# A change to a kernel

A Trainium2 kernel in raw Bass for eight cores. Each change is traced through the code before it is run; then its result is given, and at the end why.

## The inputs

From the reference program:

~~~python
D_MODEL = 1024
BATCH = 4
SEQ = 4096
DEPTH = 1
CHUNK = 64
LEFT_CHUNKS = 8
BAND = (LEFT_CHUNKS + 1) * CHUNK
D_MIX = D_MODEL
D_ATTN = D_MIX // 2
HEAD_DIM = 64
N_HEADS = D_ATTN // HEAD_DIM
D_CONV = D_MIX - D_ATTN
CONV_GROUPS = 8
CONV_WIDTH = 31
MAX_REL = 128
D_FF = 2816
D_IN = 3 * D_ATTN + 2 * D_CONV
EPS = 1e-6
NEG_INF = -1e30
kernel_name = "hymba_conformer_chunk_attn_conv_block"
def setup_inputs(seed: int = 0) -> dict:
    key = jax.random.key(seed)
    ks = jax.random.split(key, 20)
    L = DEPTH
    f32 = jnp.float32
    def normal(k, shape, scale):
        return jax.random.normal(k, shape, f32) * scale
    def gain(k, shape):
        return 1.0 + 0.02 * jax.random.normal(k, shape, f32)
    return {
        "x": jax.random.normal(ks[0], (BATCH, SEQ, D_MODEL), f32),
        "ffn1_norm": gain(ks[1], (L, D_MODEL)),
        "ffn1_gate": normal(ks[2], (L, D_MODEL, D_FF), D_MODEL ** -0.5),
        "ffn1_up": normal(ks[3], (L, D_MODEL, D_FF), D_MODEL ** -0.5),
        "ffn1_down": normal(ks[4], (L, D_FF, D_MODEL), D_FF ** -0.5),
        "mix_norm": gain(ks[5], (L, D_MODEL)),
        "w_in": normal(ks[6], (L, D_MODEL, D_IN), D_MODEL ** -0.5),
        "rel_bias": normal(ks[7], (L, 2 * MAX_REL + 1, N_HEADS), 0.1),
        "dw_kernel": normal(ks[8], (L, CONV_WIDTH, D_CONV), CONV_WIDTH ** -0.5),
        "dw_bias": normal(ks[9], (L, D_CONV), 0.02),
        "conv_ln_g": gain(ks[10], (L, D_CONV)),
        "conv_ln_b": normal(ks[11], (L, D_CONV), 0.02),
        "w_out": normal(ks[12], (L, D_MIX, D_MODEL), D_MIX ** -0.5),
        "ffn2_norm": gain(ks[13], (L, D_MODEL)),
        "ffn2_gate": normal(ks[14], (L, D_MODEL, D_FF), D_MODEL ** -0.5),
        "ffn2_up": normal(ks[15], (L, D_MODEL, D_FF), D_MODEL ** -0.5),
        "ffn2_down": normal(ks[16], (L, D_FF, D_MODEL), D_FF ** -0.5),
        "final_norm": gain(ks[17], (D_MODEL,)),
    }
~~~

## The kernel

This version passes the check below. Parts that the changes do not touch are left out, as marked.

~~~python
import numpy as np
from contextlib import ExitStack
import concourse.bass as bass
import concourse.mybir as mybir
from concourse.bass_utils import run_bass_kernel_spmd
F32 = mybir.dt.float32
BF16 = mybir.dt.bfloat16
AF = mybir.ActivationFunctionType
ALU = mybir.AluOpType
D = 1024
DFF = 2816
EPS = 1e-6
HALF = [(0, 12), (12, 10)]
CS_GAIN = 0
CS_DWB = 32
CS_LNG = 48
CS_LNB = 64
CS_RB = 80
CS_HV = 88
CS_N = 96
CC_S = 0
CC_I = 576
CC_N = 608
FB = [[(0, 1, 2), (1, 2)], [(3, 4), (3, 4)]]
OWN = [(1, 2), (3, 4)]
XS = [0, 1, 2, 0, 1]
HS = [0, 1, 2, 0, 2]
KS = [0, 1, 2, 0, 1]
STEPS = [
# ... lines 30 to 35 left out
FACTOR = [(0, 128, 256), (0, 256, 128), None, (256, 512, 128), (0, 384, 0)]
BEYOND = [(448,), (), (64, 448), (192,), ()]
def blk(b):
    return (b - 1) % 2
# ... lines 40 to 43 left out
    def scores(upto):
        nonlocal nq
        while nq < min(upto, 40):
            out.append(("qk",) + steps[nq])
            nq += 1
    def norm(e):
        b, j, s = steps[e]
        out.append(("nl", b, j))
        out.append(("at", b, j))
# ... lines 53 to 71 left out
def make_plan():
    P = []
    def gu(f, b, pc, f2):
        P.append(("gu", f, b, pc, f2))
        P.append(("gs", f, b, pc, f2))
        P.append(("gm", f, b, pc, f2))
    def sq(w, b, *kcs):
        P.extend(("sq", w, b, k) for k in kcs)
    def st(w, b, *kcs):
        P.extend(("st", w, b, k) for k in kcs)
    def rs(w, b):
        P.append(("rs", w, b))
    def ap(w, b, *kcs):
        P.extend(("ap", w, b, k) for k in kcs)
    def ffn(sb, f):
        bs = FB[sb][f]
        if sb == 0 and f == 0:
            sq(0, 1, 0, 1, 2, 3)
            gu(0, 0, 0, 0)
            st(0, 1, 0, 1, 2, 3)
            sq(0, 1, 4, 5, 6, 7)
            gu(0, 0, 0, 1)
            st(0, 1, 4, 5, 6, 7)
            rs(0, 1)
            ap(0, 1, *range(8))
            for f2 in range(2):
                gu(0, 1, 0, f2)
            for b in (0, 1):
                for f2 in range(2):
                    gu(0, b, 1, f2)
            k = 0
            for b in (0, 1):
                for f2 in range(2):
                    if k < 8:
                        sq(0, 2, k, k + 1, k + 2, k + 3)
                    gu(0, b, 2, f2)
# ... lines 108 to 156 left out
        for hf, (f0, nf) in enumerate(HALF):
# ... lines 158 to 167 left out
    def dn(f, b, hf, dg, dm2):
        P.append(("dn", f, b, hf, dg, dm2))
        P.append(("rr", f, b, hf, dg, dm2))
# ... lines 171 to 187 left out
    def last_down(sb, f, bs):
        nw = 1 if f == 0 else 3
        P.append(("tl",))
        for dm2 in range(2):
            for b in bs:
                dn(f, b, 1, 0, dm2)
        for bi, b in enumerate(bs):
            a = bs[bi - 1] if bi > 0 else None
            for i in range(6):
                if a is not None and i == 0:
                    sq(nw, a, 6, 7)
                sq(nw, b, i)
                dn(f, b, 1, 1 + i // 2, i % 2)
                if a is not None and i == 0:
                    st(nw, a, 6, 7)
                    rs(nw, a)
                st(nw, b, i)
                if a is not None and 1 <= i <= 4:
                    ap(nw, a, 2 * i - 2, 2 * i - 1)
                    if i == 4 and nw == 3:
                        P.append(("so", a))
    def last_norm(w, b):
        sq(w, b, 6, 7)
        st(w, b, 6, 7)
        rs(w, b)
        ap(w, b, *range(8))
        P.append(("so", b))
    def uc(b, c):
        P.extend([("uc", b, c), ("us", b, c), ("um", b, c)])
    def mix(sb):
# ... lines 218 to 305 left out
    def conv(sb, n):
        P.extend([("cv", sb, n), ("ce", sb, n), ("cb", sb, n)])
        if n + 5 < 16:
            P.append(("tb", sb, n + 5))
        if n >= 2:
            P.append(("cx", sb, n - 2))
    P.append(("tl",))
    sq(0, 0, 0)
    for k in range(8):
        if k < 7:
            sq(0, 0, k + 1)
        st(0, 0, k)
    rs(0, 0)
    ap(0, 0, *range(8))
    ffn(0, 0)
    mix(0)
    ffn(0, 1)
    last_norm(3, 2)
    ffn(1, 0)
    mix(1)
    ffn(1, 1)
    last_norm(3, 4)
    return P
PLAN = make_plan()
def sb_of(b):
    return 0 if b < 3 else 1
def build_nc():
    nc = bass.Bass("TRN2", target_bir_lowering=False)
    def din(name, shape):
        return nc.dram_tensor(name, list(shape), F32, kind="ExternalInput").ap()
    xin_d = din("xin", [5, 128, 4096])
# ... lines 337 to 344 left out
    gmv_d = [[nc.dram_tensor("gmv%d%d" % (sb, i), [128, 4, 528], BF16).ap() for i in range(2)] for sb in range(2)]
    cmv_d = [nc.dram_tensor("cmv%d" % sb, [128, 4, 1024], BF16).ap() for sb in range(2)]
    yout_d = nc.dram_tensor("yout", [4, 128, 4096], F32, kind="ExternalOutput").ap()
    with ExitStack() as es:
        def sb_t(name, shape, dt):
            return es.enter_context(nc.sbuf_tensor(name, list(shape), dt))
        def sem(name):
            return es.enter_context(nc.semaphore(name))
        xres = sb_t("xres", [128, 3, 8, 512], F32)
        gur = sb_t("gur", [128, 3, 4096], BF16)
        dr = sb_t("dr", [128, 6144], BF16)
        kT = sb_t("kT", [128, 3, 4, 512], BF16)
        V = sb_t("V", [128, 3, 4, 4, 192], BF16)
# ... lines 358 to 361 left out
        E = sb_t("E", [128, 8, 384], BF16)
        sq = sb_t("sq", [128, 4, 512], BF16)
        rstd = sb_t("rstd", [128, 2, 512], F32)
        cs = sb_t("cs_sb", [128, CS_N], F32)
        onesS = sb_t("onesS", [128, 128], BF16)
        ones5 = sb_t("ones5", [128, 128], BF16)
        hb = sb_t("hb", [128, 3, 8, 512], BF16)
# ... lines 369 to 371 left out
        sp2 = [es.enter_context(nc.psum_tensor("psS%d" % i, [128, 2, 512], F32)) for i in range(2)]
        pso = [es.enter_context(nc.psum_tensor("psO%d" % i, [128, 512], F32)) for i in range(4)]
        ps = [sp2[0][:, 0, :], sp2[0][:, 1, :], sp2[1][:, 0, :], sp2[1][:, 1, :]] + [t[:, :] for t in pso]
        def carve(off, nbytes, dt):
            a = scr[:, off // 4:(off + nbytes) // 4]
            return a if dt is F32 else a.bitcast(dt)
        AT = carve(0, 36864, BF16).rearrange("p (b f t) -> p b f t", b=3, f=12)
# ... lines 379 to 384 left out
        rr = carve(33024, 4096, F32).rearrange("p (i t) -> p i t", i=2)
# ... lines 386 to 388 left out
        mean_sb = tmp[:, 0, 0:256]
        var_sb = tmp[:, 0, 256:512]
        ocp = tmp[:, 1, :]
        s_cs = sem("s_cs")
        s_cc = sem("s_cc")
        s_bias = sem("s_bias")
        s_x = [[sem("s_x%d%s" % (i, p)) for p in "ab"] for i in range(3)]
        s_o = [[sem("s_o%d%s" % (i, p)) for p in "ab"] for i in range(3)]
        s_gu = [sem("s_gu%d" % i) for i in range(3)]
        s_d = [sem("s_d%d" % i) for i in range(3)]
        s_gp = [sem("s_gp%d" % i) for i in range(2)]
        s_gw = [sem("s_gw%d" % i) for i in range(2)]
        s_co = sem("s_co")
        s_cw = sem("s_cw")
        s_f = [sem("s_f%d" % i) for i in range(4)]
        st_mm = sem("st_mm")
        pr_mm = sem("pr_mm")
        dn_mm = sem("dn_mm")
        pj_mm = sem("pj_mm")
        qk_mm = sem("qk_mm")
        pv_mm = sem("pv_mm")
# ... lines 410 to 412 left out
        a_sq = sem("a_sq")
        a_ln = sem("a_ln")
        a_rs = sem("a_rs")
# ... lines 416 to 426 left out
        v_set = sem("v_set")
        v_ap = sem("v_ap")
        v_pr = sem("v_pr")
        v_rr = sem("v_rr")
# ... lines 431 to 441 left out
        v_ls = sem("v_ls")
        v_lx = sem("v_lx")
        v_wr = sem("v_wr")
        N = {}
        count = {}
        for it in PLAN:
            kind = {"uc": "gu", "us": "silu", "gs": "silu", "um": "gm"}.get(it[0], it[0])
            if kind == "wo":
                if 3 in it[3]:
                    N[("wo", it[1], it[2])] = count.get("wo", 0)
                    count["wo"] = count.get("wo", 0) + 1
                continue
            key = it
# ... lines 455 to 462 left out
                kind = "pea" if it[-1] % 2 == 0 else "pev"
                N[key + ("by",)] = kind
            N[key] = count.get(kind, 0)
            count[kind] = count.get(kind, 0) + 1
        def norm_n(w, b):
            return N["rs", w, b]
        def evac(h, key):
            key = ("pe",) + key
            h.wait_ge(a_pj if N[key + ("by",)] == "pea" else v_pj, N[key] + 1)
        GU_LOADS = []
        D_LOADS = []
        GU_FREE = []
        D_FREE = []
# ... lines 476 to 488 left out
        GU_SB = 29
        def gu_at(sb, f, pc):
            return GU_SB * sb + 18 * f + pc
        def gu_wait(h, p):
            h.wait_ge(s_gu[p % 3], 16 * (p // 3 + 1))
        def d_wait(h, p):
            h.wait_ge(s_d[p % 3], 16 * (p // 3 + 1))
        def d_buf(p):
            if p % 3 == 2:
                return gP[:, :, :, :].rearrange("p q c t -> p (q c t)")[:, 0:3072]
            return dr[:, (p % 3) * 3072:(p % 3 + 1) * 3072]
        def values(slot, tt):
            return V[:, slot, tt, :, :].rearrange("p j (x d) -> p j x d", x=3)[:, :, 0:3:2, :]
        def key_tile(b, m):
            return (KS[b - 1], m + 4) if m < 0 else (KS[b], m)
        def pe(h):
            seen = set()
            def first(*key):
                new = key not in seen
                seen.add(key)
                return new
            h.wait_ge(v_set, 1)
            for it in PLAN:
                kind = it[0]
                if kind == "st":
                    w, b, kc = it[1:]
                    i = norm_n(w, b)
                    bank = 6 + i % 2
                    if kc == 0:
                        if w == 2 and b in (1, 3):
                            h.wait_ge(v_wr, N["wr", b, 7] + 1)
                        elif i >= 2:
                            h.wait_ge(a_ln, i - 1)
                    h.wait_ge(a_sq, N["sq", w, b, kc] + 1)
                    h.matmul(ps[bank], lhsT=onesS[:, :], rhs=sq[:, N["sq", w, b, kc] % 4, :], start=(kc == 0),
                             stop=(kc == 7)).then_inc(st_mm, 1)
                elif kind == "gu":
                    f, b, pc, f2 = it[1:]
                    sb = sb_of(b)
                    u = N[it]
                    p = gu_at(sb, f, pc)
                    wv = gur[:, p % 3, :].rearrange("p (u k c) -> p u k c", u=2, k=8)
                    if first("gl", p):
                        gu_wait(h, p)
                    if u >= 2:
                        h.wait_ge(v_pr, u - 1)
                    if f == 1 and b == OWN[sb][0] and pc == 0:
                        h.wait_ge(v_wr, N["wr", OWN[sb][1], 5 + 2 * f2] + 1)
                    new = first("gu", f, b)
                    i = norm_n(0 if f == 0 else 2, b)
                    for half in range(2):
                        for kc in range(8):
                            if new and half == 0:
                                h.wait_ge(v_ap, 8 * i + kc + 1)
                            mm = h.matmul(ps[2 * (u % 2) + half], lhsT=wv[:, half, kc, f2 * 128:(f2 + 1) * 128],
                                          rhs=hb[:, HS[b], kc, :], start=(kc == 0), stop=(kc == 7))
                        mm.then_inc(pr_mm, 1)
                elif kind == "dn":
                    f, b, hf, dg, dm2 = it[1:]
# ... lines 548 to 552 left out
                    if first("dl", p):
                        d_wait(h, p)
                    if first("dn", f, b, hf):
                        h.wait_ge(v_pr, N["gu", f, b, (f0 + nf) // 2 - 1, 1] + 1)
                    if f == 1 and hf == 0 and dg == 0 and dm2 == 0:
                        h.wait_ge(v_oc, N["oc", OWN[sb][1], 3] + 1)
                        h.wait_ge(a_nl, 2 * (N["nl", OWN[sb][1], 3] + 1))
                    if w >= 2:
                        h.wait_ge(v_rr, w - 1)
                    a = FB[sb][f].index(b)
                    for fl in range(nf):
                        mm = h.matmul(ps[4 + w % 2], lhsT=wv[:, fl, dm2 * 128:(dm2 + 1) * 128],
                                      rhs=AT[:, a, fl, :], start=(fl == 0), stop=(fl == nf - 1))
                    mm.then_inc(dn_mm, 1)
                elif kind == "uc":
                    b, c = it[1:]
                    sb = sb_of(b)
                    u = N[it]
                    p = gu_at(sb, 0, 11 + c // 2)
                    wv = gur[:, p % 3, :].rearrange("p (k c) -> p k c", k=8)
                    if first("gl", p):
                        gu_wait(h, p)
                    h.wait_ge(v_pr, u - 1)
                    new = first("uc", b)
                    c0 = 448 if b == 0 else 0
                    for ab in range(2):
                        col = ((c % 2) * 2 + ab) * 128
                        for kc in range(8):
                            if new and ab == 0:
                                h.wait_ge(v_ap, 8 * norm_n(1, b) + kc + 1)
                            mm = h.matmul(ps[2 * (u % 2) + ab][:, 0:512 - c0], lhsT=wv[:, kc, col:col + 128],
                                          rhs=hb[:, HS[b], kc, c0:512], start=(kc == 0), stop=(kc == 7))
                        mm.then_inc(pr_mm, 1)
                elif kind == "pj":
                    b, which, j, bank, part = it[1:]
# ... lines 588 to 674 left out
                elif kind == "wo":
# ... lines 676 to 699 left out
                            rhs = coC[sb][:, :, kc - 4, blk(b) * 128:(blk(b) + 1) * 128].rearrange(
                                "p h (k t) -> p k h t", k=8)
                        mm = h.matmul(ps[bank], lhsT=wv[:, kc, (d % 4) * 128:(d % 4 + 1) * 128], rhs=rhs,
                                      start=(kc == 4), stop=(kc == 3))
                    if kcs[-1] == 3:
                        mm.then_inc(wo_mm, 1)
        PJ_USED = {}
        used = {}
        for it in PLAN:
            if it[0] == "pj" and it[5] == 0:
                PJ_USED[N[it[:4]]] = used.get(it[4])
                used[it[4]] = it[1:4]
        DN_BEFORE = [N["rr", 0, 0, 1, 3, 1] + 1, N["rr", 0, 4, 1, 3, 1] + 1]
        def act(h):
            h.wait_ge(s_cs, 16)
            h.wait_ge(v_set, 1)
            tl = 0
            for it in PLAN:
                kind = it[0]
                if kind == "tl":
                    if tl:
                        h.wait_ge(a_tl, tl)
                    tl += 1
                    h.activation(out=tiny[:, 1:2], in_=tiny[:, 0:1], func=AF.Ln).then_inc(a_tl, 1)
                elif kind == "ts":
                    h.wait_ge(a_tl, tl)
                    tl += 1
                    h.activation(out=tiny[:, 1:2], in_=tiny[:, 0:1], func=AF.Silu).then_inc(a_tl, 1)
                elif kind == "sq":
                    w, b, kc = it[1:]
                    q = N[it]
                    if w == 0:
                        h.wait_ge(s_x[XS[b]][kc // 4], 16 * (sb_of(b) + 1))
                    elif w == 2:
                        h.wait_ge(v_wr, N["wr", b, kc] + 1)
                    else:
                        h.wait_ge(v_rr, N["rr", w // 2, b, 1, kc // 2, kc % 2] + 1)
                    if q >= 4:
                        h.wait_ge(st_mm, q - 3)
                    h.activation(out=sq[:, q % 4, :], in_=xres[:, XS[b], kc, :], func=AF.Square).then_inc(a_sq, 1)
                elif kind == "rs":
                    w, b = it[1:]
                    i = norm_n(w, b)
                    rt = rstd[:, i % 2, :]
                    h.wait_ge(st_mm, N["st", w, b, 7] + 1)
                    if i >= 2:
                        h.wait_ge(v_ap, 8 * (i - 1))
                    h.activation(out=rt, in_=ps[6 + i % 2], func=AF.Ln, bias=EPS).then_inc(a_ln, 1)
                    h.wait_ge(a_ln, i + 1)
                    h.activation(out=rt, in_=rt, func=AF.Exp, scale=-0.5).then_inc(a_rs, 1)
                elif kind == "gs":
                    f, b, pc, f2 = it[1:]
                    u = N[it]
                    h.wait_ge(pr_mm, 2 * u + 1)
                    if u >= 2:
                        h.wait_ge(v_pr, u - 1)
                    h.activation(out=tmp[:, u % 2, :], in_=ps[2 * (u % 2)], func=AF.Silu).then_inc(a_pr, 1)
                elif kind == "us":
                    b, c = it[1:]
# ... lines 759 to 787 left out
                elif kind == "nl":
# ... lines 789 to 794 left out
                    h.wait_ge(a_nl, 2 * (a + 1))
                    h.activation(out=rr[:, a % 2, :], in_=rr[:, a % 2, :], func=AF.Exp, scale=-1.0).then_inc(a_nr, 1)
                elif kind == "lr":
                    sb = it[1]
                    h.wait_ge(v_lm, 4 * (sb + 1))
                    h.activation(out=var_sb, in_=var_sb, func=AF.Ln, bias=EPS).then_inc(a_lv, 1)
                    h.wait_ge(a_lv, sb + 1)
                    h.activation(out=var_sb, in_=var_sb, func=AF.Exp, scale=-0.5).then_inc(a_lr, 1)
                elif kind == "cb":
                    sb, n = it[1:]
                    k = N[it]
                    h.wait_ge(v_ce, k + 1)
                    if k >= 4:
                        h.wait_ge(cx_mm, k - 3)
                    h.copy(out=cb2[:, n % 4, 0, :], in_=acc[sb][:, n, :]).then_inc(a_cb, 1)
                    h.activation(out=cb2[:, n % 4, 1, :], in_=acc[sb][:, n, :], func=AF.Square).then_inc(a_cb, 1)
                elif kind == "lc":
                    sb, c = it[1:]
                    h.wait_ge(v_lx, 4 * sb + c + 1)
                    for q in range(4):
                        n = 4 * c + q
                        h.activation(out=coP[:, q, c, :], in_=acc[sb][:, n, :], func=AF.Silu,
                                     bias=cs[:, CS_LNB + n:CS_LNB + n + 1],
                                     scale=cs[:, CS_LNG + n:CS_LNG + n + 1]).then_inc(a_lc, 1)
        PJ_BANK = {it[1:4]: it[4] for it in PLAN if it[0] == "pj"}
        def dve(h):
            h.memset(V[:, 1:3, :, :, 64:128], 1.0)
            h.memset(ones5[:, :], 0.0)
            h.memset(tiny[:, :], 1.0)
            h.memset(onesS[:, :], 1.0 / 1024).then_inc(v_set, 1)
            h.wait_ge(v_set, 1)
            for p in range(4):
                h.memset(ones5[p * 32:(p + 1) * 32, p * 32:(p + 1) * 32], 1.0 / 512)
            h.wait_ge(s_cs, 16)
            h.tensor_copy(out=V[:, 0, :, :, 64:128].rearrange("p a j d -> p (a j) d"),
                          in_=cs[:, CS_HV:CS_HV + 1].unsqueeze(2).broadcast_to([128, 16, 64]))
            for it in PLAN:
                kind = it[0]
                if kind == "ap":
                    w, b, kc = it[1:]
                    i = norm_n(w, b)
                    if kc == 0:
                        h.wait_ge(a_rs, i + 1)
                    gain = cs[:, CS_GAIN + w * 8 + kc:CS_GAIN + w * 8 + kc + 1]
                    xc = xres[:, XS[b], kc, :]
                    dst = xc if w == 3 else hb[:, HS[b], kc, :]
                    h.scalar_tensor_tensor(out=dst, in0=xc, scalar=gain, in1=rstd[:, i % 2, :],
                                           op0=ALU.mult, op1=ALU.mult).then_inc(v_ap, 1)
                elif kind == "gm":
                    f, b, pc, f2 = it[1:]
                    u = N[it]
                    h.wait_ge(pr_mm, 2 * u + 2)
                    h.wait_ge(a_pr, u + 1)
                    ft = pc * 2 + f2 - (12 if pc >= 6 else 0)
                    h.tensor_tensor(out=AT[:, FB[sb_of(b)][f].index(b), ft, :], in0=ps[2 * (u % 2) + 1],
                                    in1=tmp[:, u % 2, :], op=ALU.mult).then_inc(v_pr, 1)
                elif kind == "rr":
                    f, b, hf, dg, dm2 = it[1:]
                    w = N[it]
                    xo = xres[:, XS[b], dg * 2 + dm2, :]
                    h.wait_ge(dn_mm, w + 1)
                    h.scalar_tensor_tensor(out=xo, in0=ps[4 + w % 2], scalar=0.5, in1=xo,
                                           op0=ALU.mult, op1=ALU.add).then_inc(v_rr, 1)
                elif kind == "um":
                    b, c = it[1:]
                    u = N[it]
                    h.wait_ge(a_pr, u + 1)
                    pa = ps[2 * (u % 2)]
                    if b == 0:
                        h.tensor_tensor(out=g[:, :, c, 0:8],
                                        in0=pa[:, 0:64].rearrange("p (h t) -> p h t", h=4)[:, :, 8:16],
                                        in1=tmp[:, u % 2, 0:64].rearrange("p (h t) -> p h t", h=4)[:, :, 8:16],
                                        op=ALU.mult).then_inc(v_pr, 1)
                    else:
                        t0 = 8 + blk(b) * 128
                        h.tensor_tensor(out=g[:, :, c, t0:t0 + 128].rearrange("p h (k t) -> p k h t", k=8),
                                        in0=pa.rearrange("p (k h t) -> p k h t", k=8, h=4),
                                        in1=tmp[:, u % 2, :].rearrange("p (k h t) -> p k h t", k=8, h=4),
                                        op=ALU.mult).then_inc(v_pr, 1)
                elif kind == "hs":
                    h.wait_ge(v_pr, N["um", 2, 3] + 1)
                    h.tensor_copy(out=gH[:, :, :, :], in_=g[:, :, :, 256:264]).then_inc(v_hs, 1)
                elif kind == "hc":
# ... lines 878 to 972 left out
                elif kind == "lx":
# ... lines 974 to 977 left out
                    h.tensor_tensor(out=a, in0=a, in1=var_sb.unsqueeze(1).broadcast_to([128, 4, 256]),
                                    op=ALU.mult).then_inc(v_lx, 1)
                elif kind == "wr":
                    b, d, bank = it[1:]
                    xo = xres[:, XS[b], d, :]
                    h.wait_ge(wo_mm, N["wo", b, d] + 1)
                    h.tensor_tensor(out=xo, in0=ps[bank], in1=xo, op=ALU.add).then_inc(v_wr, 1)
        def pool(h):
            gi, di = 0, 0
            def gu_load(p):
                if p >= 3:
                    h.wait_ge(*GU_FREE[p - 3])
                if p % GU_SB == 14:
                    h.wait_ge(s_gp[0], 64 * (p // GU_SB + 1))
                if p % GU_SB == 15:
                    h.wait_ge(s_gp[1], 64 * (p // GU_SB + 1))
                h.dma_start(out=gur[:, p % 3, :], in_=GU_LOADS[p]).then_inc(s_gu[p % 3], 16)
            def d_load(p):
                src, cols = D_LOADS[p]
                if p >= 3:
                    h.wait_ge(*D_FREE[p - 3])
                if p in (8, 24):
                    h.wait_ge(cv_mm, 16 * (p // 16 + 1))
                h.dma_start(out=d_buf(p)[:, 0:cols], in_=src).then_inc(s_d[p % 3], 16)
            def gu_loads(n):
                nonlocal gi
                for _ in range(n):
                    if gi < 2 * GU_SB:
                        gu_load(gi)
                        gi += 1
            def d_loads(n):
                nonlocal di
                for _ in range(n):
                    if di < len(D_LOADS):
                        d_load(di)
                        di += 1
            h.wait_ge(s_x[0][0], 16)
            gu_loads(1)
            h.wait_ge(s_x[1][0], 16)
            gu_loads(2)
            h.dma_start(out=cbf[:, :], in_=cc_d).then_inc(s_cc, 16)
            d_loads(3)
            for sb in range(2):
                for f in range(2):
                    gu_loads(2)
                    if sb == 1 and f == 0:
# ... lines 1024 to 1027 left out
                    d_loads(1)
                    if f == 0:
                        gu_loads(5)
                        d_loads(3)
                        gu_loads(2)
        def sp(h):
            def load(b):
                for p in range(2):
                    h.dma_start(out=xres[:, XS[b], 4 * p:4 * p + 4, :].rearrange("p k t -> p (k t)"),
                                in_=xin_d[b, :, 2048 * p:2048 * (p + 1)]).then_inc(s_x[XS[b]][p], 16)
            h.dma_start(out=cs[:, :], in_=cs_d).then_inc(s_cs, 16)
            load(0)
            h.wait_ge(s_gu[0], 16)
            load(1)
            h.wait_ge(s_gu[1], 16)
            load(2)
            h.wait_ge(s_gu[2], 16)
            h.dma_start(out=stage.rearrange("p h t -> p (h t)"), in_=bias_d).then_inc(s_bias, 16)
            for it in PLAN:
                kind = it[0]
                if kind == "mv":
                    sb, i = it[1:]
                    h.wait_ge(v_pr, N["um", OWN[sb][1], 2 * i + 1] + 1)
                    if sb == 0:
                        h.wait_ge(v_pr, N["um", 0, 2 * i + 1] + 1)
                    else:
                        h.wait_ge(v_hs, 2)
# ... lines 1055 to 1063 left out
                elif kind == "co":
                    sb = it[1]
                    h.wait_ge(a_lc, 16 * (sb + 1))
                    h.dma_start(out=cmv_d[sb], in_=coP.rearrange("p q c t -> p q (c t)")).then_inc(s_cw, 16)
                    h.wait_ge(s_cw, 16 * (sb + 1))
                    for q in range(4):
                        h.dma_start(out=coC[sb][q * 32:(q + 1) * 32, :, :, :].rearrange("p h c t -> p h (c t)"),
                                    in_=cmv_d[sb][:, q, :].rearrange("(h m) t -> m h t", h=4)).then_inc(s_co, 16)
                    if sb == 0:
                        load(3)
                elif kind == "so":
                    b = it[1]
                    i = norm_n(3, b)
                    parts = 4 if b == 4 else 2
                    m = 8 // parts
                    for p in range(parts):
                        h.wait_ge(v_ap, 8 * i + m * (p + 1))
                        h.dma_start(out=yout_d[b - 1, :, 512 * m * p:512 * m * (p + 1)],
                                    in_=xres[:, XS[b], m * p:m * (p + 1), :].rearrange("p k t -> p (k t)")
                                    ).then_inc(s_f[p] if b == 4 else s_o[XS[b]][p], 16)
                    if b == 1:
                        for p in range(2):
                            h.wait_ge(s_o[1][p], 16)
                            h.dma_start(out=xres[:, 1, 4 * p:4 * p + 4, :].rearrange("p k t -> p (k t)"),
                                        in_=xin_d[4, :, 2048 * p:2048 * (p + 1)]).then_inc(s_x[1][p], 16)
            for p in range(2):
                h.wait_ge(s_o[0][p], 16)
                h.wait_ge(s_o[1][p], 16)
                h.wait_ge(s_o[2][p], 16)
            for p in range(4):
                h.wait_ge(s_f[p], 16)
        with nc.Block() as block:
            @block.tensor
            def _(h):
                pe(h)
            @block.scalar
            def _(h):
                act(h)
            @block.vector
            def _(h):
                dve(h)
            @block.gpsimd
            def _(h):
                pool(h)
            @block.sync
            def _(h):
                sp(h)
    return nc
def _prep_shared(inp):
# ... lines 1113 to 1118 left out
        gu = np.empty((11, 128, 2, 8, 256), f)
# ... lines 1120 to 1144 left out
    cs = np.zeros((128, CS_N), f)
# ... lines 1146 to 1148 left out
    for off, nm in ((CS_DWB, "dw_bias"), (CS_LNG, "conv_ln_g"), (CS_LNB, "conv_ln_b")):
        v = np.asarray(inp[nm], f)[0].reshape(16, 32).T
        cs[:, off:off + 16] = np.tile(v, (4, 1))
# ... lines 1152 to 1156 left out
    S = np.zeros((4, 32, 16, 36), f)
# ... lines 1158 to 1163 left out
    cc[:, CC_I:CC_I + 32] = np.tile(np.eye(32, dtype=f), (4, 1))
# ... lines 1165 to 1172 left out
    bias = np.empty((128, 8, 2, 128), f)
# ... lines 1174 to 1178 left out
def _place(n):
    t = np.arange(n)
    tok = np.empty(n, np.int64)
    tok[(t // 64) * 64 + (t % 4) * 16 + (t % 64) // 4] = t
    return tok
# ... lines 1184 to 1189 left out
        b, half = c // 2, c % 2
# ... lines 1191 to 1202 left out
        cs = shared["cs"].copy()
# ... lines 1204 to 1207 left out
_NC_CACHE = {}
# ... lines 1209 to 1217 left out
        b, half = c // 2, c % 2
# ... lines 1219 to 1225 left out
~~~

## The check

Each version is built for the chip and then run in the instruction-level simulator with its race detector on. The run must end, and the outputs must be finite and agree with the reference within bounds. A version can fail by a data race, a semaphore race, a deadlock, NaN or inf, wrong values, a read of memory that it has not written, or a refusal by the build. The simulator fills memory that was never written with NaN and refuses most reads of bytes that still belong to an earlier tile.

## Change 1, to the kernel above

~~~diff
--- before.py
+++ after.py
@@ -86,19 +86,20 @@
     def ffn(sb, f):
         bs = FB[sb][f]
         if sb == 0 and f == 0:
+            gu(0, 0, 0, 0)
+            gu(0, 0, 0, 1)
             sq(0, 1, 0, 1, 2, 3)
-            gu(0, 0, 0, 0)
+            gu(0, 0, 1, 0)
             st(0, 1, 0, 1, 2, 3)
             sq(0, 1, 4, 5, 6, 7)
-            gu(0, 0, 0, 1)
+            P.append(("tl",))
+            gu(0, 0, 1, 1)
             st(0, 1, 4, 5, 6, 7)
             rs(0, 1)
             ap(0, 1, *range(8))
-            for f2 in range(2):
-                gu(0, 1, 0, f2)
-            for b in (0, 1):
+            for pc in range(2):
                 for f2 in range(2):
-                    gu(0, b, 1, f2)
+                    gu(0, 1, pc, f2)
             k = 0
             for b in (0, 1):
                 for f2 in range(2):
@@ -193,6 +194,9 @@
                 dn(f, b, 1, 0, dm2)
         for bi, b in enumerate(bs):
             a = bs[bi - 1] if bi > 0 else None
+            if b == 4 and nw == 3:
+                end(a)
+                continue
             for i in range(6):
                 if a is not None and i == 0:
                     sq(nw, a, 6, 7)
@@ -206,6 +210,43 @@
                     ap(nw, a, 2 * i - 2, 2 * i - 1)
                     if i == 4 and nw == 3:
                         P.append(("so", a))
+    def end(a):
+        norm = [(0, i) for i in range(6)] + [(0, 6), (0, 7), (1, 6), (1, 7)] + [(1, i) for i in range(6)]
+        k = 0
+        def stats(n):
+            nonlocal k
+            for t, i in norm[k:k + n]:
+                P.append(("th", t, i))
+                if (t, i) == (0, 7):
+                    P.append(("rt", 0))
+            k += n
+        P.extend([("sq", 3, a, 6), ("sq", 3, a, 7)])
+        for t in range(2):
+            for i in range(6):
+                P.extend([("dh", i, t), ("rh", i, t)])
+                if t == 0 and i == 0:
+                    P.extend([("st", 3, a, 6), ("st", 3, a, 7)])
+                    rs(3, a)
+                if t == 0 and 1 <= i <= 4:
+                    ap(3, a, 2 * i - 2, 2 * i - 1)
+                    if i == 4:
+                        P.append(("so", a))
+                if t == 1 and 2 <= i:
+                    P.extend([("ah", 0, 2 * i - 4), ("ah", 0, 2 * i - 3)])
+                P.append(("sh", t, i))
+                if t == 0 and i == 5:
+                    P.extend([("sh", 0, 6), ("sh", 0, 7)])
+                if t == 1 and i == 0:
+                    P.extend([("sh", 1, 6), ("sh", 1, 7)])
+                if t == 0 and i > 1:
+                    stats(1)
+                if t == 1:
+                    stats((2, 2, 2, 2, 1, 1)[i])
+        P.append(("oh", 0))
+        stats(2)
+        P.append(("rt", 1))
+        P.extend(("ah", 1, k) for k in range(8))
+        P.append(("oh", 1))
     def last_norm(w, b):
         sq(w, b, 6, 7)
         st(w, b, 6, 7)
@@ -310,11 +351,14 @@
         if n >= 2:
             P.append(("cx", sb, n - 2))
     P.append(("tl",))
+    P.append(("wm", 14))
     sq(0, 0, 0)
     for k in range(8):
         if k < 7:
             sq(0, 0, k + 1)
         st(0, 0, k)
+        P.append(("wm", 1))
+    P.append(("wm", 8))
     rs(0, 0)
     ap(0, 0, *range(8))
     ffn(0, 0)
@@ -324,7 +368,6 @@
     ffn(1, 0)
     mix(1)
     ffn(1, 1)
-    last_norm(3, 4)
     return P
 PLAN = make_plan()
 def sb_of(b):
@@ -392,7 +435,8 @@
         s_cs = sem("s_cs")
         s_cc = sem("s_cc")
         s_bias = sem("s_bias")
-        s_x = [[sem("s_x%d%s" % (i, p)) for p in "ab"] for i in range(3)]
+        s_x = [[sem("s_x%d%s" % (i, p)) for p in "abcd"] for i in range(3)]
+        s_g0 = sem("s_g0")
         s_o = [[sem("s_o%d%s" % (i, p)) for p in "ab"] for i in range(3)]
         s_gu = [sem("s_gu%d" % i) for i in range(3)]
         s_d = [sem("s_d%d" % i) for i in range(3)]
@@ -400,7 +444,7 @@
         s_gw = [sem("s_gw%d" % i) for i in range(2)]
         s_co = sem("s_co")
         s_cw = sem("s_cw")
-        s_f = [sem("s_f%d" % i) for i in range(4)]
+        s_f = [sem("s_f%d" % i) for i in range(8)]
         st_mm = sem("st_mm")
         pr_mm = sem("pr_mm")
         dn_mm = sem("dn_mm")
@@ -445,7 +489,8 @@
         N = {}
         count = {}
         for it in PLAN:
-            kind = {"uc": "gu", "us": "silu", "gs": "silu", "um": "gm"}.get(it[0], it[0])
+            kind = {"uc": "gu", "us": "silu", "gs": "silu", "um": "gm",
+                    "dh": "dn", "rh": "rr", "sh": "sq", "th": "st", "rt": "rs"}.get(it[0], it[0])
             if kind == "wo":
                 if 3 in it[3]:
                     N[("wo", it[1], it[2])] = count.get("wo", 0)
@@ -466,6 +511,10 @@
             count[kind] = count.get(kind, 0) + 1
         def norm_n(w, b):
             return N["rs", w, b]
+        def end_chunk(i):
+            return (i + 2) % 8
+        for i in range(6):
+            N["dn", 1, 4, 1, 1 + i // 2, i % 2] = N["dh", i, 1]
         def evac(h, key):
             key = ("pe",) + key
             h.wait_ge(a_pj if N[key + ("by",)] == "pea" else v_pj, N[key] + 1)
@@ -510,7 +559,10 @@
             h.wait_ge(v_set, 1)
             for it in PLAN:
                 kind = it[0]
-                if kind == "st":
+                if kind == "wm":
+                    for _ in range(it[1]):
+                        h.matmul(ps[0], lhsT=onesS[:, :], rhs=V[:, 1, 0:2, :, 64:128], start=True, stop=True)
+                elif kind == "st":
                     w, b, kc = it[1:]
                     i = norm_n(w, b)
                     bank = 6 + i % 2
@@ -528,7 +580,9 @@
                     u = N[it]
                     p = gu_at(sb, f, pc)
                     wv = gur[:, p % 3, :].rearrange("p (u k c) -> p u k c", u=2, k=8)
-                    if first("gl", p):
+                    if p == 0 and f2 == 0 and b == 0:
+                        h.wait_ge(s_g0, 16)
+                    elif first("gl", p):
                         gu_wait(h, p)
                     if u >= 2:
                         h.wait_ge(v_pr, u - 1)
@@ -537,6 +591,8 @@
                     new = first("gu", f, b)
                     i = norm_n(0 if f == 0 else 2, b)
                     for half in range(2):
+                        if half == 1 and p == 0 and f2 == 0 and b == 0:
+                            gu_wait(h, p)
                         for kc in range(8):
                             if new and half == 0:
                                 h.wait_ge(v_ap, 8 * i + kc + 1)
@@ -564,6 +620,27 @@
                         mm = h.matmul(ps[4 + w % 2], lhsT=wv[:, fl, dm2 * 128:(dm2 + 1) * 128],
                                       rhs=AT[:, a, fl, :], start=(fl == 0), stop=(fl == nf - 1))
                     mm.then_inc(dn_mm, 1)
+                elif kind == "dh":
+                    i, t = it[1:]
+                    w = N[it]
+                    f0, nf = HALF[1]
+                    p = 29 + i // 2
+                    wv = d_buf(p)[:, 0:nf * 256].rearrange("p (f c) -> p f c", f=nf)
+                    if first("dl", p):
+                        d_wait(h, p)
+                    h.wait_ge(v_rr, w - 1)
+                    for fl in range(nf):
+                        mm = h.matmul(ps[4 + w % 2][:, 0:256], lhsT=wv[:, fl, (i % 2) * 128:(i % 2 + 1) * 128],
+                                      rhs=AT[:, 1, fl, 256 * t:256 * t + 256], start=(fl == 0), stop=(fl == nf - 1))
+                    mm.then_inc(dn_mm, 1)
+                elif kind == "th":
+                    t, k = it[1:]
+                    i = N["rt", t]
+                    if N[it] == N["th", t, TH0[t]]:
+                        h.wait_ge(a_ln, i - 1)
+                    h.wait_ge(a_sq, N["sh", t, k] + 1)
+                    h.matmul(ps[6 + i % 2][:, 0:256], lhsT=onesS[:, :], rhs=sq[:, N["sh", t, k] % 4, 0:256],
+                             start=(k == TH0[t]), stop=(k == TH1[t])).then_inc(st_mm, 1)
                 elif kind == "uc":
                     b, c = it[1:]
                     sb = sb_of(b)
@@ -703,6 +780,8 @@
                                       start=(kc == 4), stop=(kc == 3))
                     if kcs[-1] == 3:
                         mm.then_inc(wo_mm, 1)
+        TH0 = [0, 6]
+        TH1 = [7, 5]
         PJ_USED = {}
         used = {}
         for it in PLAN:
@@ -711,7 +790,6 @@
                 used[it[4]] = it[1:4]
         DN_BEFORE = [N["rr", 0, 0, 1, 3, 1] + 1, N["rr", 0, 4, 1, 3, 1] + 1]
         def act(h):
-            h.wait_ge(s_cs, 16)
             h.wait_ge(v_set, 1)
             tl = 0
             for it in PLAN:
@@ -729,7 +807,7 @@
                     w, b, kc = it[1:]
                     q = N[it]
                     if w == 0:
-                        h.wait_ge(s_x[XS[b]][kc // 4], 16 * (sb_of(b) + 1))
+                        h.wait_ge(s_x[XS[b]][kc // 2], 16 * (sb_of(b) + 1))
                     elif w == 2:
                         h.wait_ge(v_wr, N["wr", b, kc] + 1)
                     else:
@@ -737,6 +815,25 @@
                     if q >= 4:
                         h.wait_ge(st_mm, q - 3)
                     h.activation(out=sq[:, q % 4, :], in_=xres[:, XS[b], kc, :], func=AF.Square).then_inc(a_sq, 1)
+                elif kind == "sh":
+                    t, k = it[1:]
+                    q = N[it]
+                    if k < 6:
+                        h.wait_ge(v_rr, N["rh", k, t] + 1)
+                    else:
+                        h.wait_ge(v_rr, N["rr", 1, 4, 1, 0, k - 6] + 1)
+                    h.wait_ge(st_mm, q - 3)
+                    h.activation(out=sq[:, q % 4, 0:256], in_=xres[:, XS[4], end_chunk(k), 256 * t:256 * t + 256],
+                                 func=AF.Square).then_inc(a_sq, 1)
+                elif kind == "rt":
+                    t = it[1]
+                    i = N[it]
+                    rt = rstd[:, i % 2, 0:256]
+                    h.wait_ge(st_mm, N["th", t, TH1[t]] + 1)
+                    h.wait_ge(v_ap, 8 * (i - 1))
+                    h.activation(out=rt, in_=ps[6 + i % 2][:, 0:256], func=AF.Ln, bias=EPS).then_inc(a_ln, 1)
+                    h.wait_ge(a_ln, i + 1)
+                    h.activation(out=rt, in_=rt, func=AF.Exp, scale=-0.5).then_inc(a_rs, 1)
                 elif kind == "rs":
                     w, b = it[1:]
                     i = norm_n(w, b)
@@ -810,6 +907,8 @@
                     h.activation(out=cb2[:, n % 4, 1, :], in_=acc[sb][:, n, :], func=AF.Square).then_inc(a_cb, 1)
                 elif kind == "lc":
                     sb, c = it[1:]
+                    if c == 0:
+                        h.wait_ge(s_cs, 16)
                     h.wait_ge(v_lx, 4 * sb + c + 1)
                     for q in range(4):
                         n = 4 * c + q
@@ -818,11 +917,12 @@
                                      scale=cs[:, CS_LNG + n:CS_LNG + n + 1]).then_inc(a_lc, 1)
         PJ_BANK = {it[1:4]: it[4] for it in PLAN if it[0] == "pj"}
         def dve(h):
-            h.memset(V[:, 1:3, :, :, 64:128], 1.0)
-            h.memset(ones5[:, :], 0.0)
             h.memset(tiny[:, :], 1.0)
-            h.memset(onesS[:, :], 1.0 / 1024).then_inc(v_set, 1)
-            h.wait_ge(v_set, 1)
+            h.memset(onesS[:, :], 1.0 / 1024)
+            h.memset(V[:, 1, :, :, 64:128], 1.0).then_inc(v_set, 1)
+            h.memset(V[:, 2, :, :, 64:128], 1.0)
+            h.memset(ones5[:, :], 0.0).then_inc(v_set, 1)
+            h.wait_ge(v_set, 2)
             for p in range(4):
                 h.memset(ones5[p * 32:(p + 1) * 32, p * 32:(p + 1) * 32], 1.0 / 512)
             h.wait_ge(s_cs, 16)
@@ -855,6 +955,21 @@
                     h.wait_ge(dn_mm, w + 1)
                     h.scalar_tensor_tensor(out=xo, in0=ps[4 + w % 2], scalar=0.5, in1=xo,
                                            op0=ALU.mult, op1=ALU.add).then_inc(v_rr, 1)
+                elif kind == "rh":
+                    i, t = it[1:]
+                    w = N[it]
+                    xo = xres[:, XS[4], end_chunk(i), 256 * t:256 * t + 256]
+                    h.wait_ge(dn_mm, w + 1)
+                    h.scalar_tensor_tensor(out=xo, in0=ps[4 + w % 2][:, 0:256], scalar=0.5, in1=xo,
+                                           op0=ALU.mult, op1=ALU.add).then_inc(v_rr, 1)
+                elif kind == "ah":
+                    t, kc = it[1:]
+                    i = N["rt", t]
+                    if kc == 0:
+                        h.wait_ge(a_rs, i + 1)
+                    xc = xres[:, XS[4], kc, 256 * t:256 * t + 256]
+                    h.scalar_tensor_tensor(out=xc, in0=xc, scalar=cs[:, CS_GAIN + 24 + kc:CS_GAIN + 24 + kc + 1],
+                                           in1=rstd[:, i % 2, 0:256], op0=ALU.mult, op1=ALU.mult).then_inc(v_ap, 1)
                 elif kind == "um":
                     b, c = it[1:]
                     u = N[it]
@@ -991,6 +1106,10 @@
                     h.wait_ge(s_gp[0], 64 * (p // GU_SB + 1))
                 if p % GU_SB == 15:
                     h.wait_ge(s_gp[1], 64 * (p // GU_SB + 1))
+                if p == 0:
+                    h.dma_start(out=gur[:, 0, 0:2048], in_=GU_LOADS[0][:, 0:2048]).then_inc(s_g0, 16)
+                    h.dma_start(out=gur[:, 0, 2048:4096], in_=GU_LOADS[0][:, 2048:4096]).then_inc(s_gu[0], 16)
+                    return
                 h.dma_start(out=gur[:, p % 3, :], in_=GU_LOADS[p]).then_inc(s_gu[p % 3], 16)
             def d_load(p):
                 src, cols = D_LOADS[p]
@@ -1011,10 +1130,10 @@
                     if di < len(D_LOADS):
                         d_load(di)
                         di += 1
-            h.wait_ge(s_x[0][0], 16)
+            h.wait_ge(s_x[0][1], 16)
+            gu_loads(2)
+            h.wait_ge(s_x[1][2], 16)
             gu_loads(1)
-            h.wait_ge(s_x[1][0], 16)
-            gu_loads(2)
             h.dma_start(out=cbf[:, :], in_=cc_d).then_inc(s_cc, 16)
             d_loads(3)
             for sb in range(2):
@@ -1031,16 +1150,17 @@
                         d_loads(3)
                         gu_loads(2)
         def sp(h):
-            def load(b):
-                for p in range(2):
-                    h.dma_start(out=xres[:, XS[b], 4 * p:4 * p + 4, :].rearrange("p k t -> p (k t)"),
-                                in_=xin_d[b, :, 2048 * p:2048 * (p + 1)]).then_inc(s_x[XS[b]][p], 16)
+            def load(b, *parts):
+                for p in parts:
+                    h.dma_start(out=xres[:, XS[b], 2 * p:2 * p + 2, :].rearrange("p k t -> p (k t)"),
+                                in_=xin_d[b, :, 1024 * p:1024 * (p + 1)]).then_inc(s_x[XS[b]][p], 16)
+            load(0, 0, 1, 2, 3)
             h.dma_start(out=cs[:, :], in_=cs_d).then_inc(s_cs, 16)
-            load(0)
             h.wait_ge(s_gu[0], 16)
-            load(1)
+            load(1, 0, 1, 2, 3)
             h.wait_ge(s_gu[1], 16)
-            load(2)
+            h.wait_ge(s_x[1][3], 16)
+            load(2, 0, 1, 2, 3)
             h.wait_ge(s_gu[2], 16)
             h.dma_start(out=stage.rearrange("p h t -> p (h t)"), in_=bias_d).then_inc(s_bias, 16)
             for it in PLAN:
@@ -1070,27 +1190,32 @@
                         h.dma_start(out=coC[sb][q * 32:(q + 1) * 32, :, :, :].rearrange("p h c t -> p h (c t)"),
                                     in_=cmv_d[sb][:, q, :].rearrange("(h m) t -> m h t", h=4)).then_inc(s_co, 16)
                     if sb == 0:
-                        load(3)
+                        load(3, 0, 1, 2, 3)
                 elif kind == "so":
                     b = it[1]
                     i = norm_n(3, b)
-                    parts = 4 if b == 4 else 2
-                    m = 8 // parts
-                    for p in range(parts):
-                        h.wait_ge(v_ap, 8 * i + m * (p + 1))
-                        h.dma_start(out=yout_d[b - 1, :, 512 * m * p:512 * m * (p + 1)],
-                                    in_=xres[:, XS[b], m * p:m * (p + 1), :].rearrange("p k t -> p (k t)")
-                                    ).then_inc(s_f[p] if b == 4 else s_o[XS[b]][p], 16)
+                    for p in range(2):
+                        h.wait_ge(v_ap, 8 * i + 4 * (p + 1))
+                        h.dma_start(out=yout_d[b - 1, :, 2048 * p:2048 * (p + 1)],
+                                    in_=xres[:, XS[b], 4 * p:4 * (p + 1), :].rearrange("p k t -> p (k t)")
+                                    ).then_inc(s_o[XS[b]][p], 16)
                     if b == 1:
                         for p in range(2):
                             h.wait_ge(s_o[1][p], 16)
-                            h.dma_start(out=xres[:, 1, 4 * p:4 * p + 4, :].rearrange("p k t -> p (k t)"),
-                                        in_=xin_d[4, :, 2048 * p:2048 * (p + 1)]).then_inc(s_x[1][p], 16)
+                            load(4, 2 * p, 2 * p + 1)
+                elif kind == "oh":
+                    t = it[1]
+                    for p in range(4):
+                        h.wait_ge(v_ap, 8 * N["rt", t] + 2 * (p + 1))
+                        h.dma_start(out=yout_d[3, :, 1024 * p:1024 * (p + 1)].rearrange(
+                                        "p (k t) -> p k t", k=2)[:, :, 256 * t:256 * t + 256],
+                                    in_=xres[:, XS[4], 2 * p:2 * (p + 1), 256 * t:256 * t + 256]
+                                    ).then_inc(s_f[4 * t + p], 16)
             for p in range(2):
                 h.wait_ge(s_o[0][p], 16)
                 h.wait_ge(s_o[1][p], 16)
                 h.wait_ge(s_o[2][p], 16)
-            for p in range(4):
+            for p in range(8):
                 h.wait_ge(s_f[p], 16)
         with nc.Block() as block:
             @block.tensor
~~~

### Trace

1. Hunks in order.
   - ffn(0,0): `gu` items are reordered and a `tl` is added (pr_mm, v_pr, banks 0-3, gur slots 0 and 1).
   - last_down hands b=4 to the new `end(a)`: `dh/rh/sh/th/rt/ah/oh` on banks 4-7, the four `sq` slots, `rstd` and `xres` slot 1.
   - `wm` warm-up matmuls write bank 0 and read V slot 1. The final `last_norm(3, 4)` is removed.
   - Semaphores: four per x slot, a new `s_g0`, eight `s_f`. Aliases share the counters dn, rr, sq, st, rs.
   - PE, ACT and DVE get branches for the new kinds. The ACT wait on s_cs moves to `lc`. DVE memsets are reordered with two v_set increments.
   - Pool splits load 0. SP loads x in quarters and stores block 4 by halves.

2. Reordered gu: does any wait break? The new order is (b0,pc0), (b0,pc1), (b1,pc0), (b1,pc1). Index u comes from plan order on PE, ACT and DVE alike, so bank pair `2*(u%2)` and `v_pr >= u-1` still agree. pc1 needs load 1, and Pool issues loads 0 and 1 together after `s_x[0][1]`. SP issues load(1) after s_gu[0]; Pool then waits `s_x[1][2]` and issues load 2. No cycle. GU_FREE is among the omitted lines.

3. Split of load 0: half 0 reads gur columns 0:2048 (k=8, c=256) after `s_g0 >= 16`, and half 1 is behind `gu_wait(h, p)`. Because `first("gl", 0)` was not called, f2=1 repeats the wait harmlessly. Both halves are covered.

4. `wm`: the rhs V[:, 1, 0:2, :, 64:128] has 2*4*64 = 512 columns, written by the third memset, which carries the v_set increment PE waits for. onesS and tiny are earlier on the DVE, whose queue is strict FIFO. Bank 0 has no reader before gu u=0, a later PE matmul with start=True. Output is 512 fp32, one bank. ones5 is refilled after `v_set >= 2`.

5. Is `cs` read by ACT too early? The first `gs` waits pr_mm, PE waited v_ap, and DVE waited s_cs before its PLAN loop. Any ACT read of cs after that is therefore ordered; the sq and rs items before it use no cs. The added `tl` waits on a_tl before rewriting tiny.

6. x quarters: kc//2 selects the quarter. Values are 16 for blocks 0-2 and 32 for blocks 3 and 4. `load(4, 2 * p, 2 * p + 1)` rewrites chunks 4p..4p+3 after s_o[1][p], matching the stored half.

7. Numbering of the end section. Let Q be the sq count when sh(0,0) is reached. Every earlier sq has its st by then in plan order: `st 3,a,6` and `7` come just before, and earlier norms are paired. So the st count is also Q.
   The sh order comes from the plan: t=0 gives k=0..5, then 6, 7, so q=Q..Q+7. At t=1, i=0, `P.append(("sh", t, i))` precedes the append of 6 and 7. Hence sh(1,0)=Q+8, sh(1,6)=Q+9, sh(1,7)=Q+10, sh(1,1)=Q+11, sh(1,2)=Q+12, sh(1,3)=Q+13.
   The th order is the `norm` list: (0,0..7)=Q..Q+7, then (1,6)=Q+8, (1,7)=Q+9, (1,0)=Q+10, (1,1)=Q+11, (1,2)=Q+12.
   The two orders differ for t=1.

8. Does the ring wait survive that difference? ACT does `h.wait_ge(st_mm, q - 3)`, meaning th number q-4 is finished. This protects the slot only if th number q-4 read the slot of sq number q-4.
   - q=Q+8: wait for th Q+4 = (0,4), same slot. Sound.
   - q=Q+11: wait for th Q+7 = (0,7), same slot. Sound.
   - q=Q+12, sh(1,2): it writes slot (Q+12)%4, the slot of sh(1,0) at Q+8. The wait is st_mm >= Q+9, met by th Q+8, which is th(1,6) and reads slot (Q+9)%4. The reader of sh(1,0) is th number Q+10, needing st_mm >= Q+11.
   The wait is two increments short.

9. Can another wait order the two? PE order follows `stats((2,2,2,2,1,1)[i])` with k=4 at the start of t=1: i=0 gives (0,4),(0,5); i=1 gives (0,6),(0,7); i=2 gives (1,6),(1,7); i=3 gives (1,0),(1,1). So PE runs dh(2,1), th(1,6), th(1,7), dh(3,1) with ten matmuls, then th(1,0).
   sh(1,2) on ACT also waits `v_rr` for rh(2,1), which needs only dh(2,1). Its ACT predecessors, including rt(0), need at most th(0,7). Nothing makes it wait for th(1,0).
   In the other direction, th(1,0) waits `a_sq >= Q+9`, that is sh(1,0) only, and dh(3,1) waits v_rr for rh(1,1). The ACT write of sq slot Q%4 and the PE read of it are unordered. ACT will usually write first, so th(1,0) would sum chunk 4's squares (i=2) instead of chunk 2's.

10. Later slots: sh(1,3)=Q+13 reuses the slot of (1,6), and st_mm >= Q+10 covers it. sh(1,4)=Q+14 reuses (1,7)'s slot; Q+11 covers it. sh(1,5)=Q+15 reuses (1,1)'s slot; Q+12 covers th(1,1). Only one slot is unsafe.

11. Deadlock in the end section? sh(1,7) waits for th(0,6), behind dh(1,1), which needs rh(5,0) only. rt(0) waits th(0,7), already fed by sh(0,7). ah(0,0) waits rt(0). No item waits on a later one of its own queue.

12. Remaining pieces: rt(0) waits `v_ap >= 8*(i-1)`, so the rstd slot of norm i-2 is free, and rt(1) does likewise. Banks 6/7 are freed by `a_ln >= i-1`. Bank 4/5 reuse has `v_rr >= w-1`. TH0=[0,6] and TH1=[7,5] match the first and last th of each half. Stores wait v_ap per chunk pair and use separate s_f semaphores. D_FREE is unseen, but `N["dn", 1, 4, ...]` is set to the later half's dh, the right last reader.

13. Weighing: the start-up changes and the other end accesses close. The fault is sq slot reuse between sh(1,2) and th(1,0), caused by sh putting k=0 before 6 and 7 while the th list puts it after. It exists on every schedule as an unordered pair. The wrong sum it leaves has only one of its eight chunks wrong, in one rstd half, and the race detector should be met before a value comparison. The forecast is a data race in SBUF.

Verdict before the run: it fails with a data race (chance of passing: 4 in 100).

### Result

The version failed with a data race.

~~~text
RaceCondition: Single-core race (core 0)
WRITE(sq) without proper synchronization with prior op READ(sq) which is PE instruction #6857, but this WRITE is only synchronized with PE instructions through #6845.
Prior Instruction I-8086 :  PE Matmult out=[dt.float32@psO2_set:[[512, 128], [1, 256]]] in=[dt.bfloat16@sq_set:[[2048, 128], [1, 256]], dt.bfloat16@onesS_set:[[128, 128], [1, 128]]] start_tensor_calc=False stop_tensor_calc=False tile_size=(128, 128) tile_position=(0, 0)  update:S[st_mm]++1
Current Instruction I-9861 : ACT Activation out=[dt.bfloat16@sq_set:[[2048, 128], [1, 256]]] in=[dt.float32@xres_set+6400:[[12288, 128], [1, 256]], 0, 1, 0] func=ActivationFunctionType.Square  update:S[a_sq]++1
~~~

## Trying a fix

Step 8 found it. ACT I-9861 reads xres_set+6400, slot 1, chunk 4, second half: sh(1,2). PE #6857 is th(1,0); #6845 is th(1,6), with th(1,7) and ten dh(3,1) matmuls between. Issuing sh in th order makes `q - 3` count the right reader.

~~~diff
--- before.py
+++ after.py
@@ -234,9 +234,9 @@
                 if t == 1 and 2 <= i:
                     P.extend([("ah", 0, 2 * i - 4), ("ah", 0, 2 * i - 3)])
+                if t == 1 and i == 0:
+                    P.extend([("sh", 1, 6), ("sh", 1, 7)])
                 P.append(("sh", t, i))
                 if t == 0 and i == 5:
                     P.extend([("sh", 0, 6), ("sh", 0, 7)])
-                if t == 1 and i == 0:
-                    P.extend([("sh", 1, 6), ("sh", 1, 7)])
                 if t == 0 and i > 1:
                     stats(1)
~~~

Both lists now run 6, 7, 0 to 5 for t=1, so each `sh` waits for the `th` that read its slot. The new order makes sh(1,0) wait for th(0,6), behind dh(1,1), which needs only rh(5,0); sh(1,4) waits for th(1,0), fed by sh(1,0). No cycle appears, and no count changes. The remaining risk is a second fault, likely in left-out lines such as D_FREE; it weighs little because the reported race lies near the end. Chance of passing: 90 in 100.

The patched version passed the check.

The run confirms that the order of `sh` closes the race and that the patched version, not run on a chip, has no second fault this check finds. It cures the fault. sh(1,0) now waits for th(0,6), where it waited for th(0,4). The forecast's "no count changes" holds for totals; sh(1,0) moves from Q+8 to Q+10. Reordering `norm` and setting `TH0[1]` to 0 would be another place.

## Why change 1 failed

The deciding rule comes from the code: a counted ring wait protects a slot only if that slot's reader is among the consumers counted or is ordered before one of them, which holds for every slot when consumers follow producer order. Before the change, `last_norm(3, 4)` and `last_down` listed `sq` and `st` in one order. A chip can be harmed: the Trainium skill's overview says engines run their own streams and meet only through semaphores.

The trace in hindsight. The forecast of a data race was right. Steps 7 and 8 decided it, by numbering both queues and finding `st_mm >= Q+9` two increments short; step 9 showed that no other wait orders the pair. One sentence of step 8 is too strong: the wait protects the slot also when its reader stands earlier than th number q-4, as step 10 finds for sh(1,3) and sh(1,4). The runs do not settle step 9's "ACT will usually write first" or the size of the wrong sum in step 13. Steps 2 and 12 left `GU_FREE` and `D_FREE` open because those lines are left out; the patched version passed with both as they were. The trace named no second fault, and the passing run showed none.

To carry over. When a ring buffer is guarded by a counted wait such as `st_mm >= q - 3`, and a change gives producer and consumer their own order lists, number both lists and check that the reader of the slot that entry q of the producer overwrites is entry q-4 of the consumer or an earlier one, or that another wait orders that reader before the write.
